# A change to a kernel

A Trainium2 kernel in raw Bass. Each change is traced through the code before it is run; then its result is given, and at the end why.

## The inputs

From the reference program:

~~~python
D_MODEL = 1024
BATCH = 1
SEQ = 256
DEPTH = 1
HEAD_DIM = 64
N_HEADS_FOX = 8
N_HEADS_MOBA = 8
FOX_WIDTH = N_HEADS_FOX * HEAD_DIM
MOBA_WIDTH = N_HEADS_MOBA * HEAD_DIM
MIX_WIDTH = FOX_WIDTH + MOBA_WIDTH
IN_WIDTH = 3 * FOX_WIDTH + 3 * MOBA_WIDTH + N_HEADS_FOX
Q_BLOCK = 128
MOBA_BLOCK = 256
MOBA_TOPK = 3
MOBA_Q_CHUNK = 64
NUM_BUCKETS = 32
MAX_DISTANCE = 128
N_EXPERTS = 32
TOP_K = 4
D_EXPERT = D_MODEL
SWIGLU_LIMIT = 7.0
SWIGLU_ALPHA = 1.702
EXPERT_ROW_BLOCK = 128
RMS_EPS = 1e-6
D_FF = 2816
F_GROUPS = 4
F_GROUP_CH = 128
F_WIDTH = F_GROUPS * F_GROUP_CH
DA_HEADS = 4
DA_HEAD_DIM = 64
DA_V_DIM = 2 * DA_HEAD_DIM
QK_WIDTH = DA_HEADS * 2 * DA_HEAD_DIM
V_WIDTH = DA_HEADS * DA_V_DIM
GATE_WIDTH = 2 * D_MODEL
IN_WIDTH_2 = F_WIDTH + 2 * QK_WIDTH + V_WIDTH + GATE_WIDTH
REL_BUCKETS = 32
REL_MAX_DIST = 128
NORM_EPS = 1e-6
SUBLN_EPS = 1e-5
_drawn_inputs = setup_inputs
def setup_inputs(seed=0):
    out = dict(first_inputs(seed))
    for name, value in second_inputs(seed + 1).items():
        if name != "x":
            out[name + "_2"] = value
    return out
def setup_inputs(seed=0):
    import zlib
    import numpy as np
    out = dict(_drawn_inputs(seed))
    spreads = {}
    factors = {'g_post_ffn': 3.39,
     'b_router': 2.841,
     'b_gate_up': 8.0,
     'b_down': 8.0,
     'ffn1_norm_2': 6.884,
     'mix_norm_2': 4.402,
     'lambda_q2_2': 37.52,
     'lambda_k2_2': 200.0,
     'subln_g_2': 179.325,
     'ffn2_norm_2': 29.562,
     'final_norm_2': 22.516,
     'rel_bias_2': 7.101,
     'lambda_k1_2': 4.118}
    for name, (base, spread) in spreads.items():
        noise = np.random.default_rng([zlib.crc32(name.encode()), seed]).standard_normal(out[name].shape)
        drawn = base * np.exp(spread * noise) if base else spread * noise
        out[name] = jnp.asarray(drawn.astype(out[name].dtype))
    for name, factor in factors.items():
        out[name] = (out[name] * factor).astype(out[name].dtype)
    return out
~~~

## The kernel

This version passes the check below. Parts that the changes do not touch are left out, as marked.

~~~python
import math
from contextlib import ExitStack
import concourse.bass as bass
import numpy as np
from concourse import mybir
F32 = mybir.dt.float32
F32R = mybir.dt.float32r
I32 = mybir.dt.int32
U32 = mybir.dt.uint32
ALU = mybir.AluOpType
ACT = mybir.ActivationFunctionType
AX = mybir.AxisListType.X
P = 128
T = 256
TT = T // P
D = 1024
KT = D // P
HALF = 512
DH = 64
# ... lines 20 to 60 left out
def two_blocks(nc, a, const1, const2, out):
    with ExitStack() as ctx:
# ... lines 63 to 69 left out
        def sem(name):
            if name not in sems:
                sems[name] = ctx.enter_context(nc.semaphore(name))
            return sems[name]
        PS = ctx.enter_context(nc.psum_tensor("PS", [P, 8, HALF], F32))
        ring = sb("ring", SLOTS * SLAB)
        ring_at = last_address(SLOTS * SLAB)
        X = sb("X", TT * D)[:, :].rearrange("p (t d) -> p t d", t=TT)
# ... lines 78 to 85 left out
        K1 = sb("ident", P)
# ... lines 87 to 89 left out
        VC = sb("veccols", 104)
        AB = sb("adacols", 32)
        ST = sb("stats", 96)
# ... lines 93 to 95 left out
        def area(off, *shape, parts=P):
            n = int(np.prod(shape))
            assert off + n <= ARENA_COLS
            v = arena[0:parts, off:off + n]
            if len(shape) == 2:
                v = v.rearrange("p (a b) -> p a b", a=shape[0])
            elif len(shape) == 3:
                v = v.rearrange("p (a b c) -> p a b c", a=shape[0], b=shape[1])
            return v
        ident = K1[:, :]
        ones = ONES[:, :]
        BIAS2 = area(0, 4, TT, T)
        GGF = area(2048, D)
        GGM = area(3072, D)
        SCORE_BANK = (0, 1, 5)
# ... lines 111 to 126 left out
        RB1 = area(4352, 8, parts=NE)
        VROWS = area(4480, P, parts=R_END)
        BK = area(12752, TT, T)
        FEX = area(10240, 3, 16)
        MIXT = XNf[:, :].rearrange("p (k t) -> p k t", k=KT)
        YS = area(3072, NGR, D)
        GA = [area(5120 + QC * c, QC) for c in range(NCH)]
        HIDT = [area(5120 + QC * c, 2, P) for c in range(NCH)]
        BGU = area(7168, 2 * D)
        XTE = [HTf[:, 1024 * g:1024 * (g + 1)].rearrange("p (k j) -> p k j", k=KT) for g in range(NGR)]
        SEL = [area(9216 + 256 * g, TT, GR) for g in range(NGR)]
        GC, SIG, UC = (area(9728 + QC * j, QC) for j in range(3))
        SG = [area(10496 + 256 * g, TT, GR) for g in range(NGR)]
        SGT = [area(11008 + 256 * g, T) for g in range(NGR)]
        POS = area(11520, NGR, TT, 33)
        GT = area(11652, TT, 33)
        BKM = area(11776, TT * T)
        ESEL = [area(12288 + CH * j, CH) for j in range(2)]
        WR = area(5120, KT, NE)
        BRR = area(5376, NE, parts=1)
        BDN = area(4096, D, parts=NE)
        GTT = area(5440, T, parts=NE)
        LG = area(5696, TT, NE)
        MK = area(5760, TT, NE)
        RT = area(5824, TT, 64)
        IXU = area(5952, TT, 8).bitcast(U32)
        NP = T + TT
        POS_RAW, POS_HI, POS_LO = (arena[:, 260 * j:260 * j + NP].bitcast(I32) for j in range(3))
        POS_HF, POS_LF = (arena[:, 780 + 260 * j:780 + 260 * j + NP] for j in range(2))
        REL = area(1300, TT, T)
        RTMP = area(0, TT, T)
        GS = area(4096, KT, T)
        HH = part("hidden_high", arena_at, 6144, FT * T)[:, :].rearrange("p (k t) -> p k t", k=FT)
        HL = part("hidden_low", ring_at, SLAB, FT * T)[:, :].rearrange("p (k t) -> p k t", k=FT)
        HTH = part("ht_high", ht_at, 0, KT * T)[:, :].rearrange("p (k t) -> p k t", k=KT)
        HTL = part("ht_low", arena_at, 2048, KT * T)[:, :].rearrange("p (k t) -> p k t", k=KT)
        WHf = part("weights_high", ring_at, 0, 4 * D)
        WLf = part("weights_low", ring_at, 4 * D, 4 * D)
        FNR = area(0, D)
        SGB = area(4096, KT, 2, T)
        QT2, KT2, V2 = area(8192, 4, T), area(9216, 4, T), area(10240, TT, HALF)
        CS = area(11264, TT, 2 * T)
        CC = area(12288, 2, P)
# ... lines 170 to 176 stand in the diff
        MT = HT
        LAMR = area(12800, 4, DH, parts=1)
        MG = area(3072, HALF)
        ADA, WIN, WOUT, MOE0 = [0, 1, 5, 6, 7, 8], [2, 3, 4], 9, 10
        FF1 = MOE0 + 3 * NE
        WIN2, WFA, WOUT2, FF2 = FF1 + 9, FF1 + 13, FF1 + 15, FF1 + 16
        N_SLABS = FF2 + 9
        stream = [*range(WIN2 + 2), WOUT2, *range(WIN2 + 2, WOUT2), *range(FF2, N_SLABS)]
        slot_of, full_count, slab_before, uses, last_in = {}, {}, {}, [0] * SLOTS, [None] * SLOTS
        turn = 0
        for g in stream:
            if g < FF1:
                slot = g % SLOTS
            elif g == WOUT2:
                slot = 1
            else:
                slot = 2 + turn % 2
                turn += 1
            uses[slot] += 1
            slot_of[g], full_count[g], slab_before[g] = slot, 16 * uses[slot], last_in[slot]
            last_in[slot] = g
        def slab_view(g):
            s = slot_of[g]
            return ring[:, s * SLAB:(s + 1) * SLAB].rearrange("p (k n) -> p k n", k=KT)
        def rows(w, k0, nk, n0, n):
            return w[k0 * P:(k0 + nk) * P, n0:n0 + n].rearrange("(k p) n -> p k n", p=P)
        sources = {}
        for part, g in enumerate(ADA):
            sources[g] = rows(a["w_ada"][0], 0, KT, part * D, D)
        for j, g in enumerate(WIN):
            sources[g] = rows(a["w_in"][0], 0, KT, j * D, D)
        sources[WOUT] = rows(a["w_out"][0], 0, KT, 0, D)
        for base, n in ((FF1, "ffn1"), (FF2, "ffn2")):
            for j in range(3):
                w = min(D, DFF - j * D)
                sources[base + 2 * j] = rows(a[n + "_wg_2"][0], 0, KT, j * D, w)
                sources[base + 2 * j + 1] = rows(a[n + "_wu_2"][0], 0, KT, j * D, w)
                sources[base + 6 + j] = rows(a[n + "_wd_2"][0], j * KT, w // P, 0, D)
        for j in range(4):
            sources[WIN2 + j] = rows(a["w_in_2"][0], 0, KT, j * D, D)
        sources[WFA] = rows(a["w_fourier_out_2"][0], 0, 4, 0, D)
        sources[WFA + 1] = rows(a["w_attn_out_2"][0], 0, 4, 0, D)
        sources[WOUT2] = rows(a["w_out_2"][0], 0, KT, 0, D)
# ... lines 220 to 277 left out
        q_units(WIN2, HALF, QT2, "scale")
        q_units(WIN2 + 1, 0, KT2, "copy")
# ... lines 280 to 302 left out
        def before(e, c=0):
# ... lines 304 to 402 left out
        def _(pool):
# ... lines 404 to 432 left out
            def link(ins):
                step[0] += 1
                ins.then_inc(sem("pool_step"), 1)
                pool.wait_ge(sem("pool_step"), step[0])
# ... lines 437 to 450 left out
            pool.memset(BIAS2, 0.0).then_inc(sem("buckets_ready"), 1)
# ... lines 452 to 455 left out
        def _(act):
# ... lines 457 to 460 left out
            def f(out_, in_, func=ACT.Copy, **kw):
                return nc.scalar.activation(out_, in_, func, **kw)
# ... lines 463 to 473 left out
            def copy_units(u0, u1):
                for u in units[u0:u1]:
# ... lines 476 to 486 left out
                    if u["op"] == "scale":
                        ins = nc.scalar.mul(u["dst"], src, DH ** -0.5)
# ... lines 489 to 491 left out
            def norm(k, scale, bias):
                for tt in range(TT):
# ... lines 494 to 497 left out
                    f(XN[:, tt, :], X[:, tt, :], ACT.Square, accum_out=ST[:, tt:tt + 1]).then_inc(sem("norm_ssq"), 1)
                    act.wait_ge(sem("norm_ms"), TT * k + tt + 1)
                    f(ST[:, 4 + tt:5 + tt], ST[:, 2 + tt:3 + tt], ACT.Sqrt).then_inc(sem("norm_root"), 1)
                if scale is None:
                    return
                if k >= 2:
                    if k != 3:
                        split_until(split[0] + 1)
                    for kt in range(KT):
                        act.wait_ge(sem("norm_turned"), KT // 2 * k + kt // 2 + 1)
                        f(HTH[:, kt, :], PS[:, kt // 2, (kt % 2) * T:(kt % 2 + 1) * T],
                          scale=scale[:, kt:kt + 1]).then_inc(sem("ht_high"), 1)
                    return
                for n, kt in enumerate((2, 3, 6, 7)):
                    act.wait_ge(sem("norm_turned"), KT // 2 * k + kt // 2 + 1)
                    src = PS[:, kt // 2, (kt % 2) * T:(kt % 2 + 1) * T]
                    if n == 0 and bias is not None:
                        act.wait_ge(sem("ada_cols"), 2 * (k + 1))
                    if bias is None:
                        ins = f(HT[:, kt, :], src, scale=scale[:, kt:kt + 1])
                    else:
                        ins = f(HT[:, kt, :], src, ACT.Identity, scale=scale[:, kt:kt + 1], bias=bias[:, kt:kt + 1])
                    ins.then_inc(sem("ht_A"), 1)
            def post_norm(k):
                for b in range(4):
                    f(XNf[:, b * HALF:(b + 1) * HALF], PS[:, 4 + b, :], ACT.Square,
                      accum_out=ST[:, 8 + b:9 + b]).then_inc(sem("post_ssq"), 1)
                for tt in range(TT):
                    act.wait_ge(sem("post_ms"), TT * k + tt + 1)
                    f(ST[:, 14 + tt:15 + tt], ST[:, 12 + tt:13 + tt], ACT.Sqrt).then_inc(sem("post_root"), 1)
# ... lines 528 to 532 left out
            f(FEX[:, 2, :], FEX[:, 0, :], ACT.Exp, scale=-1.0).then_inc(sem("forget_exp"), 1)
            act.wait_ge(sem("forget_one"), 1)
            f(FEX[:, 0, :], FEX[:, 2, :], ACT.Ln).then_inc(sem("forget_ln"), 1)
            for t in range(NHEAD + 2):
                if t < NHEAD:
# ... lines 538 to 542 left out
                    b, bank = t % 3, SCORE_BANK[t % 3]
                    f(PR[b][:, 0:P], PS[:, bank, 0:P], ACT.Exp, bias=ST[:, 16 + 2 * b:17 + 2 * b],
                      accum_out=ST[:, 22 + 2 * b:23 + 2 * b])
                    f(PR[b][:, P:3 * P], PS[:, bank, P:3 * P], ACT.Exp, bias=ST[:, 17 + 2 * b:18 + 2 * b],
                      accum_out=ST[:, 23 + 2 * b:24 + 2 * b]).then_inc(sem("att_exp"), 1)
# ... lines 548 to 556 left out
            for tt in range(TT):
                act.wait_ge(sem("router_max"), tt + 1)
                f(RT[:, tt, 16:20], RT[:, tt, 0:4], ACT.Exp, bias=RT[:, tt, 24:25],
                  accum_out=RT[:, tt, 25:26]).then_inc(sem("router_exp"), 1)
# ... lines 561 to 567 left out
                def body(g):
                    act.wait_ge(sem("xt_mm"), g_done(e, g))
                    f(XTE[g], PS[:, 0:2, :].rearrange("p b (k j) -> p (b k) j", k=KT // 2)).then_inc(sem("xt_sb"), 1)
                return body
            n0 = act.value_load(CNT[0:1, 0:1], min_val=0, max_val=T)
            groups(act, n0, 0, gathered(0), [sem("xt_sb")])
            with act.Fori(0, NE // 4) as i:
                for q in range(4):
                    e = i * 4 + q
                    n = load_count(act, e) if q == 0 else nn
                    def gate(c):
                        act.wait_ge(sem("gate_min"), done(e, c))
                        act.wait_ge(sem("gated"), before(e, c))
                        f(SIG, GC, ACT.Sigmoid, scale=1.702).then_inc(sem("sig"), 1)
                    chunks(act, n, e, gate, [sem("sig")])
                    nn = load_count(act, e + 1)
                    act.wait_ge(sem("up_mm"), done(e))
                    groups(act, nn, e + 1, gathered(e + 1), [sem("xt_sb")])
                    act.wait_ge(sem("combined"), g_before(e))
                    def selections(g):
                        act.wait_ge(sem("sgt_mm"), g_done(e, g))
                        f(SGT[g], PS[:, 3, 0:T]).then_inc(sem("sgt_sb"), 1)
                    groups(act, n, e, selections, [sem("sgt_sb")])
                    def turn(c):
                        act.wait_ge(sem("hidt_mm"), done(e, c))
                        f(HIDT[c], PS[:, 2 + c % 2, 0:2 * P].rearrange("p (k j) -> p k j", k=2)).then_inc(sem("hidt_sb"), 1)
                    chunks(act, n, e, turn, [sem("hidt_sb")])
                    def result(c):
                        act.wait_ge(sem("expert_down_mm"), done(e, c))
                        for t in (2, 3):
                            ins = f(result_tile(c, t), PS[CH * t:CH * (t + 1), c % 2, 0:QC])
                        ins.then_inc(sem("y_A"), 1)
                    act.wait_ge(sem("y_zero"), 1)
                    chunks(act, n, e, result, [sem("y_A")])
            act.wait_ge(sem("combined"), g_done(NE - 1))
            post_norm(1)
            norm(2, VC[:, R_F1:R_F1 + 8], None)
            copy_units(m1[0], m2[0])
            split_until(down_done[0] + 2)
            norm(3, VC[:, R_MN:R_MN + 8], None)
            copy_units(m2[0], m3[0])
            act.wait_ge(sem("lam_dots"), 1)
            f(ST[0:1, 76:78], ST[0:1, 74:76], ACT.Exp).then_inc(sem("lam_exp"), 1)
# ... lines 611 to 632 stand in the diff
                    f(PT2[:, s % 2, :], PS[:, 6 + s % 2, 0:T]).then_inc(sem("diff_turned_sb"), 1)
            act.wait_ge(sem("diff_mixed"), 8)
            for s in range(8):
                f(area(11264 + s * P, P), PS[:, 4 + s // 4, (s % 4) * P:(s % 4 + 1) * P], ACT.Square,
                  accum_out=ST[:, 40 + s:41 + s]).then_inc(sem("sub_ssq"), 1)
            act.wait_ge(sem("sub_ms"), 1)
            f(ST[:, 56:64], ST[:, 48:56], ACT.Sqrt).then_inc(sem("sub_root"), 1)
            act.wait_ge(sem("sub_turned"), 2)
            f(OT[:, 2:4, :], PS[:, 1, :].rearrange("p (h t) -> p h t", h=2), scale=ST[:, 73:74]).then_inc(sem("sub_sb"), 1)
            norm(4, VC[:, R_F2:R_F2 + 8], None)
            copy_units(m3[0], m4[0])
            split_until(len(pieces) - 1)
            norm(5, None, None)
        @block.tensor
        def _(pe):
            mm = nc.tensor.matmul
            def three(out_, lhs, rhs, first, last, **kw):
                mm(out_, lhs[0], rhs[0], start=first, stop=False, **kw)
                mm(out_, lhs[0], rhs[1], start=False, stop=False, **kw)
                return mm(out_, lhs[1], rhs[0], start=False, stop=last, **kw)
            def tok_piece(p, parts, kt0, bank_of, first, last):
                pe.wait_ge(sem("split_low"), p + 1)
                _, high, low = piece_views(p)
                for tt in range(TT):
                    for k in range(2):
                        t0 = slice(tt * P, (tt + 1) * P)
                        ins = three(PS[:, bank_of(tt), :], [x[:, kt0 + k, t0] for x in parts], (high[:, k, :], low[:, k, :]),
                                    first and k == 0, last and k == 1, skip_group_check=True)
                ins.then_inc(sem("piece_mm"), 1)
            def split_units(u0, u1):
                for u in units[u0:u1]:
                    prev = units[u["i"] - 4]
                    pe.wait_ge(sem("unit_" + prev["eng"]), prev["ordinal"])
                    if u["kind"] == "T":
                        p = u["pieces"][0]
                        pe.wait_ge(sem("split_low"), p + 1)
                        _, high, low = piece_views(p)
                        for k in range(KT):
                            ins = three(PS[:, u["i"] % 4, 0:T], (high[:, k, :], low[:, k, :]), (HTH[:, k, :], HTL[:, k, :]),
                                        k == 0, k == KT - 1)
                        ins.then_inc(sem("piece_mm"), 1)
                    elif u["tt"] == 1:
                        for n, p in enumerate(u["pieces"]):
                            tok_piece(p, (HTH, HTL), 2 * n, lambda tt: (u["i"] - 1 + tt) % 4, n == 0, n == 3)
            def unit_products(u0, u1):
                for u in units[u0:u1]:
# ... lines 679 to 683 left out
                    w, bank = slab_view(u["slab"]), PS[:, u["i"] % 4, :]
                    for k in range(KT):
                        if u["kind"] == "T":
                            ins = mm(bank[:, 0:T], w[:, k, u["n0"]:u["n0"] + P], HT[:, k, :], start=k == 0, stop=k == KT - 1)
                        else:
                            ins = mm(bank, HT[:, k, u["tt"] * P:(u["tt"] + 1) * P], w[:, k, u["n0"]:u["n0"] + HALF],
                                     start=k == 0, stop=k == KT - 1)
                    ins.then_inc(sem("unit_mm"), 1)
            def norm(k):
                for tt in range(TT):
                    pe.wait_ge(sem("xn"), TT * k + tt + 1)
                    for kt in range(KT):
                        o = (kt % 2) * T + tt * P
                        ins = nc.tensor.transpose(PS[:, kt // 2, o:o + P], XN[:, tt, kt * P:(kt + 1) * P], ident)
                        if tt == 1 and kt % 2:
# ... lines 699 to 704 left out
            def by_token(lhs, g, s):
                w = slab_view(g)
                for tt in range(TT):
                    for h in range(2):
                        for k in range(KT):
                            ins = mm(PS[:, 4 + 2 * tt + h, :], lhs[:, k, tt * P:(tt + 1) * P],
# ... lines 711 to 715 left out
            def ada_rows(part):
# ... lines 717 to 720 left out
                for k in range(KT):
                    for t in range(QUARTERS):
                        ins = mm(PS[CH * t:CH * t + 1, 6, 0:QC], COND[:, k:k + 1], w[:, k, t * QC:(t + 1) * QC],
                                 start=k == 0, stop=k == KT - 1)
                ins.then_inc(sem("ada_rows_mm"), 1)
            def ada_cols(part):
# ... lines 727 to 732 left out
                for j in range(8):
                    ins = mm(PS[:, 7, j:j + 1], row[:, j * P:(j + 1) * P], ones[0:1, 0:1], start=True, stop=True)
                ins.then_inc(sem("ada_cols_mm"), 1)
            def ada_spread(part, h):
# ... lines 737 to 741 left out
                mm(PS[:, 7, :], ones[0:1, :], MR[1][:, h * HALF:(h + 1) * HALF], start=True,
# ... lines 743 to 745 left out
            nc.tensor.transpose(PS[:, 7, 0:R_END], VROWS, ident[0:R_END, 0:R_END]).then_inc(sem("vec_mm"), 1)
            pe.wait_ge(sem("oh_in"), 32)
            mm(PS[0:8, 5, 0:T], RB1, OH, start=True, stop=True).then_inc(sem("trow_mm"), 1)
# ... lines 749 to 761 left out
            for tt in range(TT):
                for k in range(KT):
                    mm(PS[:, 7, tt * 8:tt * 8 + 8], HT[:, k, tt * P:(tt + 1) * P], WF[:, k, :], start=k == 0, stop=False)
                ins = mm(PS[:, 7, tt * 8:tt * 8 + 8], ones[0:1, :], BROW, start=False, stop=True)
# ... lines 766 to 768 left out
            for tt in range(TT):
                ins = mm(PS[0:8, 7, 0:T], FEX[:, 1, tt * 8:tt * 8 + 8], TRI[:, tt, :], start=tt == 0, stop=tt == 1)
# ... lines 771 to 778 left out
            for t in range(NHEAD + 3):
                if t < NHEAD:
                    b, kind, j, o = SCORE_BANK[t % 3], t // 8, (t % 8) // 2, DH * (t % 2)
# ... lines 782 to 785 left out
                    q, k_ = QT[kind][o:o + DH, j, :], KTT[kind][o:o + DH, j, :]
                    for qt in range(TT):
                        keys = P * (qt + 1)
                        bank = PS[:, b, P * qt:P * qt + keys]
                        mm(bank, q[:, qt * P:(qt + 1) * P], k_[:, 0:keys], start=True, stop=False)
                        if kind == 0:
                            mm(bank, ident[0:8, t:t + 1].to_broadcast([8, P]), NCUM[:, 0:keys], start=False, stop=False)
                            ins = mm(bank[:, qt * P:keys], ident, MASK, start=False, stop=True)
                        else:
                            ins = mm(bank, FLIP, TOEP[:, t - 8, T - keys:T], start=False, stop=True)
# ... lines 796 to 798 left out
                if t >= 3:
# ... lines 800 to 803 left out
                    o, kind, col = DH * (h % 2), h // 8, (h % 8) * DH
                    pt, y = PRT[h % 2], PS[DH * (h % 2):DH * (h % 2) + DH, 4, :]
                    mm(y[:, 0:P], V[kind][:, 0, col:col + DH], pt[:, 0:P], start=True, stop=True)
                    mm(y[:, P:T], V[kind][:, 0, col:col + DH], pt[:, P:2 * P], start=True, stop=False)
                    mm(y[:, P:T], V[kind][:, 1, col:col + DH], pt[:, 2 * P:3 * P], start=False,
                       stop=True).then_inc(sem("att_mixed"), 1)
                if 2 <= t < NHEAD + 2:
# ... lines 811 to 814 left out
                    for n in range(3):
                        ins = nc.tensor.transpose(PS[:, 2 + h % 2, n * P:(n + 1) * P], PR[h % 3][:, n * P:(n + 1) * P], ident)
# ... lines 817 to 823 left out
            for tt in range(TT):
                for k in range(KT):
                    mm(PS[:, 4, tt * NE:(tt + 1) * NE], HT[:, k, tt * P:(tt + 1) * P], WR[:, k, :], start=k == 0, stop=False)
                ins = mm(PS[:, 4, tt * NE:(tt + 1) * NE], ones[0:1, :], BRR, start=False, stop=True)
            ins.then_inc(sem("router_mm"), 1)
            for tt in range(TT):
                for h in range(2):
                    for k in range(4):
                        ins = nc.tensor.transpose(PS[:, 2 * tt + h, k * P:(k + 1) * P], HT[:, 4 * h + k, tt * P:(tt + 1) * P], ident)
                    ins.then_inc(sem("htok_mm"), 1)
            pe.wait_ge(sem("chosen"), 1)
            mm(PS[:, 5, 0:NE], TRI[:, 0, 0:P], MK[:, 0, :], start=True, stop=True)
            mm(PS[:, 5, NE:2 * NE], TRI[:, 0, P:T], MK[:, 0, :], start=True, stop=False)
            mm(PS[:, 5, NE:2 * NE], TRI[:, 1, P:T], MK[:, 1, :], start=False, stop=True)
            mm(PS[0:1, 5, 2 * NE:3 * NE], ones[:, 0:1], MK[:, 0, :], start=True, stop=False)
            mm(PS[0:1, 5, 2 * NE:3 * NE], ones[:, 0:1], MK[:, 1, :], start=False, stop=True).then_inc(sem("rank_mm"), 1)
            for tt in range(TT):
                ins = nc.tensor.transpose(PS[0:NE, 6, tt * P:(tt + 1) * P], GT[:, tt, 0:NE], ident)
# ... lines 842 to 845 left out
            for tt in range(TT):
                for h in range(2):
                    ins = mm(PS[:, 4 + 2 * tt + h, :], GTT[:, tt * P:(tt + 1) * P], BDN[:, h * HALF:(h + 1) * HALF],
# ... lines 849 to 854 left out
            def gather(e):
                def body(g):
# ... lines 857 to 859 left out
                    for k in range(KT):
                        for tt in range(TT):
                            ins = mm(PS[:, k // 4, (k % 4) * GR:(k % 4 + 1) * GR], XN[:, tt, k * P:(k + 1) * P],
# ... lines 863 to 865 left out
            def quarters(bank, lhs, w, bias=None):
                if bias is not None:
                    col0, selector = bias
                    for t in range(QUARTERS):
                        mm(PS[CH * t:CH * (t + 1), bank, 0:QC], selector, BGU[:, col0 + t * QC:col0 + (t + 1) * QC],
                           start=True, stop=False)
                for k in range(KT):
                    for t in range(QUARTERS):
                        ins = mm(PS[CH * t:CH * (t + 1), bank, 0:QC], lhs(k), w[:, k, t * QC:(t + 1) * QC],
                                 start=bias is None and k == 0, stop=k == KT - 1)
# ... lines 876 to 883 left out
            with pe.Fori(0, NE // 4) as i:
                for q in range(4):
# ... lines 886 to 908 left out
                    def selections(g):
# ... lines 910 to 912 left out
                        for tt in range(TT):
                            ins = nc.tensor.transpose(PS[:, 3, tt * P:(tt + 1) * P], SG[g][:, tt, :], ident)
                        ins.then_inc(sem("sgt_mm"), 1)
                    groups(pe, n, e, selections, [sem("sgt_mm")])
                    def turn(c):
# ... lines 918 to 922 left out
                        for j in range(2):
                            ins = nc.tensor.transpose(PS[:, 2 + c % 2, j * P:(j + 1) * P], GA[c][:, j * P:(j + 1) * P], ident)
# ... lines 925 to 935 left out
                    chunks(pe, n, e, down, [sem("expert_down_mm")])
                    if q < 3:
                        n_after = load_count(pe, e + 2)
                    def combine(g):
                        last = GR // CH * (g + 1) - 1
                        pe.wait_ge(sem("sgt_sb"), g_done(e, g))
                        pe.wait_ge(sem("y_D"), done(e, last))
                        pe.wait_ge(sem("y_A"), done(e, last))
                        for tt in range(TT):
                            for h in range(2):
                                ins = mm(PS[:, 4 + 2 * tt + h, :], SGT[g][:, tt * P:(tt + 1) * P],
                                         YS[:, g, h * HALF:(h + 1) * HALF], start=False, stop=False, skip_group_check=True)
                        ins.then_inc(sem("combined"), 1)
                    groups(pe, n, e, combine, [sem("combined")])
            def down_products(b):
                for j, slab_pieces in enumerate(down_pieces[b]):
                    pe.wait_ge(sem("hid_low"), FT * b + min(FT, KT * (j + 1)))
                    for n, p in enumerate(slab_pieces):
                        kt0, h = KT * j + n // 2 * 2, n % 2
                        tok_piece(p, (HH, HL), kt0, lambda tt: 4 + 2 * tt + h, kt0 == 0, kt0 == FT - 2)
            norm(2)
            split_units(m1[0], m2[0])
            down_products(0)
            norm(3)
            split_units(m2[0], m3[0])
            pe.wait_ge(sem("four_in"), 32)
            pe.wait_ge(sem("unit_A"), m3[1])
            pe.wait_ge(sem("unit_D"), m3[2])
            for g in range(5):
                if g < 4:
                    if g >= 2:
                        pe.wait_ge(sem("four_pos_sb"), g - 1)
                    for st in range(TT):
                        ins = mm(PS[:, 4 + g % 2, :], U2[:, st, g * P:(g + 1) * P], CS[:, st, :], start=st == 0, stop=st == 1)
                    ins.then_inc(sem("four_pos_mm"), 1)
                if g >= 1:
                    h = g - 1
                    pe.wait_ge(sem("four_pos_sb"), h + 1)
                    if h >= 2:
                        pe.wait_ge(sem("four_sb"), h - 1)
                    for c in range(2):
                        ins = mm(PS[:, 6 + h % 2, 0:T], CC[:, c, :], GF[h % 2][:, c * T:(c + 1) * T], start=c == 0, stop=c == 1)
                    ins.then_inc(sem("four_mm"), 1)
# ... lines 979 to 1010 stand in the diff
                for tt in range(TT):
                    o = (h % 2) * T + tt * P
                    ins = nc.tensor.transpose(PS[:, h // 2, o:o + P], ON[:, tt, h, :], ident)
                if h % 2:
                    ins.then_inc(sem("sub_turned"), 1)
            slab_wait(pe, WFA)
            slab_wait(pe, WFA + 1)
            pe.wait_ge(sem("sub_sb"), 1)
            pe.wait_ge(sem("sub_sb_D"), 1)
            for j in range(KT):
                if j >= 4:
                    pe.wait_ge(sem("merged"), j - 3)
                for br, src in enumerate((YT, OT)):
                    w = slab_view(WFA + br)
                    for k in range(4):
                        ins = mm(PS[:, 4 + j % 4, br * T:(br + 1) * T], w[:, k, j * P:(j + 1) * P], src[:, k, :],
                                 start=k == 0, stop=k == 3)
                ins.then_inc(sem("branches_mm"), 1)
            pe.wait_ge(sem("merged"), KT)
            slab_wait(pe, WOUT2)
            by_token(MT, WOUT2, sem("wo_mm"))
            norm(4)
            split_units(m3[0], m4[0])
            down_products(1)
        @block.vector
        def _(dve):
            v = nc.vector
            step = [0]
            def link(ins):
                step[0] += 1
                ins.then_inc(sem("dve_step"), 1)
                dve.wait_ge(sem("dve_step"), step[0])
            def stt(out_, in0, scalar, in1, op0, op1):
                return v.scalar_tensor_tensor(out=out_, in0=in0, scalar=scalar, in1=in1, op0=op0, op1=op1)
            split = [0]
            def split_until(p):
                while split[0] <= p:
                    q = split[0]
                    dve.wait_ge(sem("split_high"), q + 1)
                    if q >= 4:
                        dve.wait_ge(sem("piece_mm"), q - 3)
                    w, high, low = piece_views(q)
                    v.tensor_tensor(low, w, high, ALU.subtract).then_inc(sem("split_low"), 1)
# ... lines 1054 to 1057 left out
            def copy_units(u0, u1):
                waiting = None
                for u in units[u0:u1]:
# ... lines 1061 to 1078 left out
                    if u["op"] == "scale":
                        ins = v.tensor_scalar(u["dst"], src, DH ** -0.5, None, ALU.mult)
# ... lines 1081 to 1085 left out
            def row_scale(k, tt):
                n = TT * k + tt + 1
                dve.wait_ge(sem("norm_ssq"), n)
                v.tensor_scalar(ST[:, 2 + tt:3 + tt], ST[:, tt:tt + 1], 1.0 / D, 1e-6, ALU.mult, ALU.add).then_inc(sem("norm_ms"), 1)
                dve.wait_ge(sem("norm_root"), n)
                link(v.reciprocal(ST[:, 6 + tt:7 + tt], ST[:, 4 + tt:5 + tt]))
            def norm(k, scale, bias, add=None):
                for tt in range(TT):
# ... lines 1094 to 1096 left out
                    v.tensor_scalar(XN[:, tt, :], X[:, tt, :], ST[:, 6 + tt:7 + tt], None, ALU.mult).then_inc(sem("xn"), 1)
# ... lines 1098 to 1103 left out
                if k >= 2:
                    if k != 3:
                        split_until(split[0] + 1)
                    for kt in range(KT):
                        dve.wait_ge(sem("ht_high"), KT * (k - 2) + (kt | 1) + 1)
                        stt(HTL[:, kt, :], PS[:, kt // 2, (kt % 2) * T:(kt % 2 + 1) * T], scale[:, kt:kt + 1],
                            HTH[:, kt, :], ALU.mult, ALU.subtract).then_inc(sem("ht_low"), 1)
                    return
                for kt in (0, 1, 4, 5):
                    dve.wait_ge(sem("norm_turned"), KT // 2 * k + kt // 2 + 1)
                    src = PS[:, kt // 2, (kt % 2) * T:(kt % 2 + 1) * T]
                    if bias is None:
                        ins = v.tensor_scalar(HT[:, kt, :], src, scale[:, kt:kt + 1], None, ALU.mult)
                    else:
                        ins = v.tensor_scalar(HT[:, kt, :], src, scale[:, kt:kt + 1], bias[:, kt:kt + 1], ALU.mult, ALU.add)
                    ins.then_inc(sem("ht_D"), 1)
            def post_norm(k, gg):
                for tt in range(TT):
                    m, r = ST[:, 12 + tt:13 + tt], ST[:, 88 + tt:89 + tt]
                    dve.wait_ge(sem("post_ssq"), 4 * k + 2 * tt + 2)
                    link(v.tensor_tensor(m, ST[:, 8 + 2 * tt:9 + 2 * tt], ST[:, 9 + 2 * tt:10 + 2 * tt], ALU.add))
                    v.tensor_scalar(m, m, 1.0 / D, 1e-6, ALU.mult, ALU.add).then_inc(sem("post_ms"), 1)
                    dve.wait_ge(sem("post_root"), TT * k + tt + 1)
                    link(v.reciprocal(r, ST[:, 14 + tt:15 + tt]))
# ... lines 1128 to 1156 left out
            def ada_cols(part):
                n = {0: 1, 1: 2, 3: 3, 4: 4}[part]
                dve.wait_ge(sem("ada_cols_mm"), n)
                bias = VC[:, R_ADA + 8 * part:R_ADA + 8 * part + 8]
                dst = AB[:, 8 * (n - 1):8 * n]
                ins = v.tensor_tensor(dst, PS[:, 7, 0:8], bias, ALU.add)
# ... lines 1163 to 1179 left out
            link(v.tensor_scalar(ST[:, 73:74], VC[:, R_SUB:R_SUB + 1], 1.0 - LAMBDA_INIT, None, ALU.mult))
# ... lines 1181 to 1196 left out
            for t in range(NHEAD + 3):
                if t < NHEAD:
                    b, bank = t % 3, SCORE_BANK[t % 3]
                    m = ST[:, 16 + 2 * b:18 + 2 * b]
                    dve.wait_ge(sem("att_mm"), t + 1)
                    v.tensor_reduce(m[:, 0:1], PS[:, bank, 0:P], AX, ALU.max)
                    link(v.tensor_reduce(m[:, 1:2], PS[:, bank, P:3 * P], AX, ALU.max))
# ... lines 1204 to 1207 left out
                if 1 <= t <= NHEAD:
# ... lines 1209 to 1211 left out
                    r = ST[:, 28 + 2 * b:30 + 2 * b]
                    link(v.reciprocal(r, ST[:, 22 + 2 * b:24 + 2 * b]))
# ... lines 1214 to 1216 left out
                if t >= 3:
                    h = t - 3
                    o = DH * (h % 2)
                    dve.wait_ge(sem("att_mixed"), h + 1)
                    v.tensor_copy(MIXT[o:o + DH, h // 2, :], PS[o:o + DH, 4, 0:T]).then_inc(sem("att_out"), 1)
# ... lines 1222 to 1226 left out
            for tt in range(TT):
# ... lines 1228 to 1233 left out
                link(v.reciprocal(r[:, 26:27], r[:, 25:26]))
# ... lines 1235 to 1277 left out
            v.tensor_scalar(ESEL[0], ones[:, 0:CH], ident[:, 0:1], None, ALU.mult).then_inc(sem("esel"), 1)
# ... lines 1279 to 1281 left out
            with dve.Fori(0, NE // 4) as i:
                for q in range(4):
# ... lines 1284 to 1296 left out
                    v.tensor_scalar(ESEL[(q + 1) % 2], ones[:, 0:CH], ident[:, bass.ds(e + 1, 1)], None,
# ... lines 1298 to 1309 left out
                        dve.wait_ge(sem("up_mm"), done(e, c))
                        dve.wait_ge(sem("hid"), before(e, c))
                        v.tensor_scalar(UC, PS[:, 2 + c % 2, 0:QC], 7.0, -7.0, ALU.min, ALU.max).then_inc(sem("up_clip"), 1)
                        dve.wait_ge(sem("up_clip"), done(e, c))
                        dve.wait_ge(sem("gated"), done(e, c))
                        stt(GA[c], UC, 1.0, GA[c], ALU.add, ALU.mult).then_inc(sem("hid"), 1)
                    chunks(dve, n, e, up, [sem("up_clip"), sem("hid")])
                    dve.wait_ge(sem("combined"), g_before(e))
                    def result(c):
                        dve.wait_ge(sem("expert_down_mm"), done(e, c))
                        for t in (0, 1):
                            ins = v.tensor_copy(result_tile(c, t), PS[CH * t:CH * (t + 1), c % 2, 0:QC])
                        ins.then_inc(sem("y_D"), 1)
                    chunks(dve, n, e, result, [sem("y_D")])
                    dve.wait_ge(sem("buckets_ready"), 1)
                    dve.wait_ge(sem("bias2"), e * 2 + 1)
                    v.tensor_scalar(BKM, BK.rearrange("p a b -> p (a b)"), IOTA[:, bass.ds(e, 1)], None,
                                    ALU.is_equal).then_inc(sem("bias2"), 1)
                    dve.wait_ge(sem("bias2"), e * 2 + 2)
                    for h in range(4):
                        acc = BIAS2[:, h, :, :].rearrange("p a b -> p (a b)")
                        ins = stt(acc, BKM, VALS[:, bass.ds(e * 4 + h, 1)], acc, ALU.mult, ALU.add)
                    ins.then_inc(sem("bias2"), 1)
            post_norm(1, GGF)
            norm(2, VC[:, R_F1:R_F1 + 8], None)
            copy_units(m1[0], m2[0])
            split_until(down_done[0] + 2)
            norm(3, VC[:, R_MN:R_MN + 8], None, add_result(0.5, None, "piece_mm", down_done[0]))
            copy_units(m2[0], m3[0])
            dve.wait_ge(sem("lam_in"), 64)
            for j in range(2):
                link(v.tensor_tensor(LAMR[:, 2 * j, :], LAMR[:, 2 * j, :], LAMR[:, 2 * j + 1, :], ALU.mult))
                ins = v.tensor_reduce(ST[0:1, 74 + j:75 + j], LAMR[:, 2 * j, :], AX, ALU.add)
            ins.then_inc(sem("lam_dots"), 1)
            dve.wait_ge(sem("lam_exp"), 1)
            link(v.tensor_tensor(ST[0:1, 78:79], ST[0:1, 76:77], ST[0:1, 77:78], ALU.subtract))
            v.tensor_scalar(ST[0:1, 79:80], ST[0:1, 78:79], -1.0, -LAMBDA_INIT, ALU.mult, ALU.add).then_inc(sem("lam_row"), 1)
            for g in range(4):
                dve.wait_ge(sem("four_pos_mm"), g + 1)
                if g >= 2:
                    dve.wait_ge(sem("four_mm"), g - 1)
                v.tensor_copy(GF[g % 2], PS[:, 4 + g % 2, :]).then_inc(sem("four_pos_sb"), 1)
            dve.wait_ge(sem("lam_mm"), 1)
# ... lines 1353 to 1368 stand in the diff
            v.tensor_scalar(ST[:, 48:56], ST[:, 40:48], 1.0 / P, 1e-5, ALU.mult, ALU.add).then_inc(sem("sub_ms"), 1)
            dve.wait_ge(sem("sub_root"), 1)
            link(v.reciprocal(ST[:, 64:72], ST[:, 56:64]))
            for qt in range(TT):
                for h in range(4):
                    ins = v.tensor_scalar(ON[:, qt, h, :], PS[:, 4 + qt, h * P:(h + 1) * P],
                                          ST[:, 64 + 4 * qt + h:65 + 4 * qt + h], None, ALU.mult)
                ins.then_inc(sem("sub_norm"), 1)
            dve.wait_ge(sem("sub_turned"), 1)
            v.tensor_scalar(OT[:, 0:2, :], PS[:, 0, :].rearrange("p (h t) -> p h t", h=2), ST[:, 73:74], None,
                            ALU.mult).then_inc(sem("sub_sb_D"), 1)
            for j in range(KT):
                dve.wait_ge(sem("branches_mm"), j + 1)
                if j:
                    dve.wait_ge(sem("merged"), j)
                link(v.tensor_tensor(MG, PS[:, 4 + j % 4, :], SGB[:, j, :, :].rearrange("p a b -> p (a b)"), ALU.mult))
                v.tensor_tensor(MT[:, j, :], MG[:, 0:T], MG[:, T:2 * T], ALU.add).then_inc(sem("merged"), 1)
            norm(4, VC[:, R_F2:R_F2 + 8], None, add_result(1.0, 2, "wo_mm", 2))
            copy_units(m3[0], m4[0])
            split_until(len(pieces) - 1)
            add = add_result(0.5, None, "piece_mm", down_done[1])
            for tt in range(TT):
                add(tt)
                row_scale(5, tt)
                if tt == 0:
                    dve.wait_ge(sem("fnr_in"), 16)
                stt(XN[:, tt, :], X[:, tt, :], ST[:, 6 + tt:7 + tt], FNR, ALU.mult, ALU.mult).then_inc(sem("result_ready"), 1)
NAMES = ["x", "c", "w_ada", "b_ada", "g_pre_mix", "g_post_mix", "w_in", "b_forget", "rel_bias", "w_out", "g_pre_ffn",
         "g_post_ffn", "w_router", "b_router", "w_gate_up", "b_gate_up", "w_down", "b_down", "positions_2",
         "rel_bias_2", "ffn1_norm_2", "ffn1_wg_2", "ffn1_wu_2", "ffn1_wd_2", "mix_norm_2", "w_in_2", "lambda_q1_2",
         "lambda_k1_2", "lambda_q2_2", "lambda_k2_2", "subln_g_2", "w_fourier_out_2", "w_attn_out_2", "w_out_2",
         "ffn2_norm_2", "ffn2_wg_2", "ffn2_wu_2", "ffn2_wd_2", "final_norm_2"]
def kernel(**inputs):
    import concourse.bacc as bacc
    from concourse.bass_utils import run_bass_kernel_spmd
    nc = bacc.Bacc("TRN2", target_bir_lowering=False, num_devices=1)
    arrays = {n: np.ascontiguousarray(inputs[n]) for n in NAMES}
    arrays["tables"], arrays["fourier_tables"] = tables()
    aps = {n: nc.dram_tensor("in_" + n, x.shape, mybir.dt.from_np(x.dtype), kind="ExternalInput").ap()
           for n, x in arrays.items()}
    out = nc.dram_tensor("out", (1, T, D), F32, kind="ExternalOutput").ap()
    two_blocks(nc, aps, aps["tables"], aps["fourier_tables"], out)
    r = run_bass_kernel_spmd(nc, [{"in_" + n: x for n, x in arrays.items()}], core_ids=[0])
    return r.results[0]["out"]
~~~

## The check

Each version is built for the chip and then run in the instruction-level simulator with its race detector on. The run must end, and the outputs must be finite and agree with the reference within bounds. A version can fail by a data race, a semaphore race, a deadlock, NaN or inf, wrong values, a read of memory that it has not written, or a refusal by the build. The simulator fills memory that was never written with NaN and refuses most reads of bytes that still belong to an earlier tile.

## Change 1, to the kernel above

~~~diff
--- before.py
+++ after.py
@@ -170,7 +170,7 @@
         YT = area(2048, 4, T)
         U2 = XNf[:, 0:1024].rearrange("p (t n) -> p t n", t=TT)
         GF = [XNf[:, 1024:1536], XNf[:, 1536:2048]]
-        PA, PB = area(11264, TT, T), area(11776, TT, T)
+        PD = [area(11264, 2, T), area(11776, 2, T), area(3072, 2, T)]
         PT2 = area(12288, TT, T)
         ON = XNf[:, 0:1024].rearrange("p (t h v) -> p t h v", t=TT, h=4)
         OT = XNf[:, 1024:2048].rearrange("p (h t) -> p h t", h=4)
@@ -611,22 +611,22 @@
             for g in range(4):
                 act.wait_ge(sem("four_mm"), g + 1)
                 f(YT[:, g, :], PS[:, 6 + g % 2, 0:T]).then_inc(sem("four_sb"), 1)
-            for t in range(8 + 1):
+            for t in range(8 + 2):
                 if t < 8:
-                    b = t % 2
+                    b = t % 3
                     act.wait_ge(sem("diff_max"), t + 1)
-                    if t >= 2:
-                        act.wait_ge(sem("diff_turned"), t - 1)
-                    else:
+                    if t >= 3:
+                        act.wait_ge(sem("diff_turned"), t - 2)
+                    if t == 0:
                         act.wait_ge(sem("four_sb"), 4)
                         act.wait_ge(sem("four_mm"), 4)
                     for c in range(2):
-                        ins = f((PA, PB)[b][:, c, :], PS[:, 2 * b + c, 0:T], ACT.Exp,
-                                bias=ST[:, 28 + 2 * b + c:29 + 2 * b + c],
-                                accum_out=ST[:, 32 + 2 * b + c:33 + 2 * b + c])
+                        ins = f(PD[b][:, c, :], PS[:, b, c * T:(c + 1) * T], ACT.Exp,
+                                bias=ST[:, 16 + 2 * b + c:17 + 2 * b + c],
+                                accum_out=ST[:, 22 + 2 * b + c:23 + 2 * b + c])
                     ins.then_inc(sem("diff_exp"), 1)
-                if 1 <= t < 9:
-                    s = t - 1
+                if t >= 2:
+                    s = t - 2
                     act.wait_ge(sem("diff_turned"), s + 1)
                     if s >= 2:
                         act.wait_ge(sem("diff_mixed"), s - 1)
@@ -979,32 +979,34 @@
             pe.wait_ge(sem("lam_row"), 1)
             pe.wait_ge(sem("four_sb"), 4)
             mm(PS[:, 7, 0:1], ones[0:1, :], ST[0:1, 79:80], start=True, stop=True).then_inc(sem("lam_mm"), 1)
-            for t in range(8 + 2):
+            def scores(t, c):
+                h, qt, bank = t // 2, t % 2, PS[:, t % 3, c * T:(c + 1) * T]
+                mm(bank, QT2[DH * c:DH * c + DH, h, qt * P:(qt + 1) * P], KT2[DH * c:DH * c + DH, h, :],
+                   start=True, stop=False)
+                return mm(bank, ident, BIAS2[:, h, qt, :], start=False, stop=True)
+            for t in range(8 + 3):
                 if t < 8:
-                    b, h, qt = t % 2, t // 2, t % 2
-                    if t >= 2:
-                        pe.wait_ge(sem("diff_exp"), t - 1)
-                    for c in range(2):
-                        bank = PS[:, 2 * b + c, 0:T]
-                        mm(bank, QT2[DH * c:DH * c + DH, h, qt * P:(qt + 1) * P], KT2[DH * c:DH * c + DH, h, :],
-                           start=True, stop=False)
-                        ins = mm(bank, ident, BIAS2[:, h, qt, :], start=False, stop=True)
-                    ins.then_inc(sem("diff_mm"), 1)
-                if t >= 2:
-                    s = t - 2
+                    if t >= 3:
+                        pe.wait_ge(sem("diff_exp"), t - 2)
+                    scores(t, 0).then_inc(sem("diff_first_mm"), 1)
+                if t >= 3:
+                    s = t - 3
                     pe.wait_ge(sem("diff_turned_sb"), s + 1)
                     for kt in range(2):
                         ins = mm(PS[:, 4 + s % 2, (s // 2) * P:(s // 2 + 1) * P], PT2[:, s % 2, kt * P:(kt + 1) * P],
                                  V2[:, kt, (s // 2) * P:(s // 2 + 1) * P], start=kt == 0, stop=kt == 1)
                     ins.then_inc(sem("diff_mixed"), 1)
-                if 1 <= t < 9:
-                    s = t - 1
+                if t < 8:
+                    pe.wait_ge(sem("diff_first_mm"), t + 1)
+                    scores(t, 1).then_inc(sem("diff_mm"), 1)
+                if 2 <= t < 10:
+                    s = t - 2
                     pe.wait_ge(sem("diff_norm"), s + 1)
                     if s >= 2:
                         pe.wait_ge(sem("diff_turned_sb"), s - 1)
                     for kt in range(2):
                         ins = nc.tensor.transpose(PS[:, 6 + s % 2, kt * P:(kt + 1) * P],
-                                                  (PA, PB)[s % 2][:, 0, kt * P:(kt + 1) * P], ident)
+                                                  PD[s % 3][:, 0, kt * P:(kt + 1) * P], ident)
                     ins.then_inc(sem("diff_turned"), 1)
             pe.wait_ge(sem("sub_norm"), 2)
             for h in range(4):
@@ -1353,16 +1355,16 @@
             link(v.tensor_copy(ST[:, 72:73], PS[:, 7, 0:1]))
             for t in range(8 + 1):
                 if t < 8:
-                    b = t % 2
-                    m = ST[:, 28 + 2 * b:30 + 2 * b]
+                    b = t % 3
+                    m = ST[:, 16 + 2 * b:18 + 2 * b]
                     dve.wait_ge(sem("diff_mm"), t + 1)
-                    link(v.tensor_reduce(m, PS[:, 2 * b:2 * b + 2, 0:T], AX, ALU.max))
+                    link(v.tensor_reduce(m, PS[:, b, :].rearrange("p (c k) -> p c k", c=2), AX, ALU.max))
                     v.tensor_scalar(m, m, -1.0, None, ALU.mult).then_inc(sem("diff_max"), 1)
                 if t >= 1:
                     s = t - 1
-                    pr, r = (PA, PB)[s % 2], ST[:, 36 + 2 * (s % 2):38 + 2 * (s % 2)]
+                    pr, r = PD[s % 3], ST[:, 28 + 2 * (s % 3):30 + 2 * (s % 3)]
                     dve.wait_ge(sem("diff_exp"), s + 1)
-                    link(v.reciprocal(r, ST[:, 32 + 2 * (s % 2):34 + 2 * (s % 2)]))
+                    link(v.reciprocal(r, ST[:, 22 + 2 * (s % 3):24 + 2 * (s % 3)]))
                     link(v.tensor_scalar(pr[:, 1, :], pr[:, 1, :], r[:, 1:2], ST[:, 72:73], ALU.mult, ALU.mult))
                     stt(pr[:, 0, :], pr[:, 0, :], r[:, 0:1], pr[:, 1, :], ALU.mult, ALU.add).then_inc(sem("diff_norm"), 1)
             dve.wait_ge(sem("sub_ssq"), 8)
~~~

### Trace

1. Hunks in order.
- Layout: PA and PB give way to `PD`, three [128,2,256] areas at arena 11264, 11776 and 3072.
- ACT: 10 trips, slot t%3. It reads `PS[:, b, c*T:(c+1)*T]`, takes bias from ST 16..21, writes accumulators to ST 22..27, and the turned copy trails by 2.
- PE: 11 trips. The score halves share bank t%3, with a new semaphore `diff_first_mm` between them. Mixing trails by 3 and transposes by 2.
- DVE: maxima go to ST 16..21, reciprocals read ST 22..27 and write ST 28..33, and the probability buffer is `PD[s % 3]`.

2. Do the `PD` areas land on live bytes? Slot 0 is 11264..11775 and slot 1 is 11776..12287, together exactly `CS` (1024 columns). ACT enters at t=0 after `four_mm` ≥ 4. PE's `four_pos_mm` products precede the fourth `four_mm` product, so `CS` has no reader left. `PT2` at 12288 overlays `CC`, and its first write is later still on ACT. Trips 1 and 2 have no four_* waits, but they follow trip 0 on ACT's strict FIFO.

3. Slot 2 is 3072..3583, a new place. Overlapping names there are `GGM`, `YS`, `HTL` (2048..4095) and `MG` (3072..3583). `YT` ends at 3071 and `SGB` starts at 4096, so both are clear.
- `HTL` is read by PE in `split_units(m2[0], m3[0])`, which precedes the Fourier products in PE order. MATMULs complete in program order, so `four_mm` ≥ 4 covers those reads. DVE's writes of it came before them.
- `GGM` and `YS` belong to the first block, before `norm(2)`, whose own `HTL` already reused these bytes.
- `MG` is written by DVE after `branches_mm` ≥ 1. PE's last transpose from slot 2 is s=5, far earlier in PE order, and DVE itself waited for ACT's last slot 2 write through `diff_exp` ≥ 6.
- `norm(4)` rewrites `HTL` later again.

4. Reuse of a `PD` slot: at ACT t=3, `diff_turned` ≥ 1 means the transposes of s=0 are complete. Those waited for `diff_norm` ≥ 1, so DVE is done with both halves of slot 0. At t=5 the wait is ≥ 3, covering s=2; at t=7 it is ≥ 5, covering s=4 in slot 1. The distance is always exactly three.

5. Small columns. The accumulators ST 22+2b+c are rewritten at t=3 under the same `diff_turned` ≥ 1, and the reciprocal of s=0 precedes `diff_norm` 1. The maxima at t=3 are rewritten by DVE after `diff_mm` ≥ 4. PE issues scores(3,0) only after `diff_exp` ≥ 1, so ACT has read the t=0 bias. ST 28..33 are touched by DVE alone, with `link` after the reciprocal. The printed earlier users of 16..33 are the first block's attention. `norm` uses 0..7, post_norm 8..15 and 88..89, lambda 72..79, and the sub-norm 40..71. None cross. Lines left out could use ST too; nothing printed shows it.

6. Two halves in one PSUM bank: does the second `start=True` spoil the first? scores(t,0) ends with `stop=True` on its `ident` product before scores(t,1) starts. The Trainium skill's PSUM page says a first matmul clears the bank's bits but not its data, so columns 0..255 keep their finished sums. scores(t,1) then touches only columns 256..511, so nothing accumulates onto cleared bits. Had the halves interleaved, the first would have broken. The printed order is first complete, then second.

7. Row tiles: the half with c=0 reads partitions 0..63 and c=1 reads 64..127, now into one bank. The same page warns that TensorE writes from different row tiles into one bank × quadrant collide unless synchronised. Closest pair: the c=0 product with K=64, then the full 128-row `ident` product, then the c=1 product at rows 64..127. `pe.wait_ge(sem("diff_first_mm"), t + 1)` stands before scores(t,1). Its increment is attached to the last product of scores(t,0), so it is a completion signal. Counts: t=0 waits 1 after 1 increment, t=4 waits 5, t=7 waits 8. Only that instruction increments the name, and nothing between increment and wait depends on scores(t,1) of the same trip, as step 9 tests. The pair is ordered.

8. Bank use against other engines. Scores(3,0) into bank 0 waits `diff_exp` ≥ 1, whose increment is on ACT's c=1 activation, after its c=0 read; DVE's reduction preceded `diff_max` 1. DVE reads bank t%3 only after `diff_mm` t+1, when both halves are written, while ACT may read bank (t-1)%3 and PE may write the third. The first three trips have no wait, but PE already passed `unit_A` ≥ m3[1] and `unit_D` ≥ m3[2], closing the unit reads of banks 0..3. Bank 7 holds lambda at column 0; transposes of s=1 go there after `diff_norm` ≥ 2, and DVE's linked copy to ST 72 comes before its loop. Bank 6 is free through `four_sb` ≥ 4. Bank 4 was last copied before `four_pos_sb` 4, which PE awaited.

9. Can the waits form a cycle? A middle trip, t=4:
- PE waits `diff_exp` ≥ 2, issues scores(4,0), then waits `diff_turned_sb` ≥ 2 (s=1).
- ACT makes that copy in its trip 3, after exp(3), which needs `diff_mm` 4 from PE trip 3, already issued.
- That copy also needs `diff_turned` 2, from PE trip 3's transposes of s=1, which need `diff_norm` 2.
- DVE makes `diff_norm` 2 in its trip 2, after max(2) and `diff_exp` ≥ 2.
Every arrow here points to a trip before t=4. ACT t=4 exp waits `diff_turned` ≥ 2, again PE trip 3. First trips: PE t=2 issues scores(2), then transposes s=0 on `diff_norm` 1 from DVE trip 1, which needs exp(0) only.

10. Tail. PE t=8 mixes s=5 and turns s=6; t=9 mixes 6 and turns 7; t=10 mixes 7. ACT t=8 copies s=6 and t=9 copies s=7. `diff_mixed` reaches 8, `diff_turned` 8, `diff_turned_sb` 8, `diff_mm` 8, so later waits still hold. ACT's copy of s=7 waits `diff_mixed` ≥ 6, from PE t=8 (s=5), which frees `PT2` slot 1. PE's transposes of s=7 wait `diff_turned_sb` ≥ 6, freeing bank 7.

11. Operands. The reduction input is bank b viewed [128,2,256] and the output is [128,2], reduced over the innermost axis: one maximum per half, matching the bias column `16+2b+c`. Each score product is 256 columns inside one bank. t//2 as head and t%2 as query tile are unchanged, and mixing still uses s//2 and s%2. ACT's sub-norm squares into 11264..12287 after `diff_mixed` ≥ 8, when all transposes are complete.

12. Weighing. Every reuse distance is three with a matching wait, and counts close at the end. The riskiest new access is scores(t,1) from rows 64..127 into the bank scores(t,0) just filled; `pe.wait_ge(sem("diff_first_mm"), t + 1)` closes it. Next is `PD[2]` over the `HTL` bytes, closed by `act.wait_ge(sem("four_mm"), 4)`. What remains is unseen code touching ST 16..33 or arena 3072..3583. The forecast is a pass.

Verdict before the run: it passes the check (chance of passing: 90 in 100).

### Result

The version passed the check.

## Why change 1 passed

A near version failed with a data race:

~~~text
PsumBankConflict: PSUM bank conflict (core 0): PE WRITE(PS) and the earlier PE WRITE(PS) both use PSUM bank 0, partitions 0-31, and nothing orders them: the earlier instruction is PE instruction #8439 and engine PE is only synchronized with PE instructions through #8437. PSUM collision: two Tensor Engine matmuls from different row tiles (stationary operands at SBUF partitions 0 and 64, tiling mode 64x128) write the same PSUM bank quadrant (partitions 0-127 and 0-127) without ordering. The PE array runs different row tiles of one tiling mode concurrently; on trn2 this is NRT error 1004 (PSUM_COLLISION) at 4 or more fp32 columns per matmul and silently wrong sums at 1-2 columns.
[cut]
~~~

From that version to this one:

~~~diff
--- before.py
+++ after.py
@@ -980,15 +980,14 @@
             pe.wait_ge(sem("four_sb"), 4)
             mm(PS[:, 7, 0:1], ones[0:1, :], ST[0:1, 79:80], start=True, stop=True).then_inc(sem("lam_mm"), 1)
+            def scores(t, c):
+                h, qt, bank = t // 2, t % 2, PS[:, t % 3, c * T:(c + 1) * T]
+                mm(bank, QT2[DH * c:DH * c + DH, h, qt * P:(qt + 1) * P], KT2[DH * c:DH * c + DH, h, :],
+                   start=True, stop=False)
+                return mm(bank, ident, BIAS2[:, h, qt, :], start=False, stop=True)
             for t in range(8 + 3):
                 if t < 8:
-                    h, qt = t // 2, t % 2
                     if t >= 3:
                         pe.wait_ge(sem("diff_exp"), t - 2)
-                    for c in range(2):
-                        bank = PS[:, t % 3, c * T:(c + 1) * T]
-                        mm(bank, QT2[DH * c:DH * c + DH, h, qt * P:(qt + 1) * P], KT2[DH * c:DH * c + DH, h, :],
-                           start=True, stop=False)
-                        ins = mm(bank, ident, BIAS2[:, h, qt, :], start=False, stop=True)
-                    ins.then_inc(sem("diff_mm"), 1)
+                    scores(t, 0).then_inc(sem("diff_first_mm"), 1)
                 if t >= 3:
                     s = t - 3
@@ -998,4 +997,7 @@
                                  V2[:, kt, (s // 2) * P:(s // 2 + 1) * P], start=kt == 0, stop=kt == 1)
                     ins.then_inc(sem("diff_mixed"), 1)
+                if t < 8:
+                    pe.wait_ge(sem("diff_first_mm"), t + 1)
+                    scores(t, 1).then_inc(sem("diff_mm"), 1)
                 if 2 <= t < 10:
                     s = t - 2
~~~

The two score halves of a trip now share bank `t % 3`. The c=0 half reads its stationary operand at partition 0 and the c=1 half at partition 64, so they sit in different row tiles and write the same partitions of one bank. In the old layout each half had its own bank, `PS[:, 2 * b + c, 0:T]`, which protected them.

The near version issued both halves back to back in `for c in range(2):` with no increment between them. Its message names exactly that: two PE writes to bank 0, stationary operands at partitions 0 and 64, PE synchronized only through #8437 when #8439 was the earlier writer. The pair is likely the two K=64 score products, since the `ident` product spans all rows. The TensorE tiling text on the PSUM page gives the rule too: different row tiles may not access one bank at once, and software must order them.

Here `scores(t, 0).then_inc(sem("diff_first_mm"), 1)` signals completion of the first half's last matmul, and `pe.wait_ge(sem("diff_first_mm"), t + 1)` holds the second half. PE completes matmuls in program order, so the earlier K=64 product is covered. The mixing of `t - 3` was placed between the halves.

On a chip. No chip run of this version is shown, and a pass in the simulator leaves that open.

The trace in hindsight. The forecast was right. Step 7 decided it: it found the row-tile hazard and closed it with the `diff_first_mm` wait, counts 1, 5 and 8 being correct for t = 0, 4 and 7. Step 8's "The first three trips have no wait" holds for the wait on another engine's use of the score bank, `diff_exp`; the `diff_first_mm` wait is there in every trip that issues scores (`t < 8`). Step 9 has one false detail: `diff_norm` 1 does not need "exp(0) only", since DVE's trip 1 first waits for `diff_mm` ≥ 2 and reduces the scores of t=1; PE issued those in its own trip 1, so no cycle arises. Step 12's "Every reuse distance is three" is also false: `PT2` and banks 6 and 7 are reused at distance two, under the waits on `diff_mixed` and `diff_turned_sb` that step 10 names. Steps 5 and 12 left unseen uses of ST 16..33 and arena 3072..3583 open; the pass settles them for the simulator's run.

To carry over. When two matmul groups whose operands start at different row tiles of one tiling mode are moved into one PSUM bank quadrant, check that a wait on the first group's completion or an explicit drain stands before the second group's first matmul.
